# A change to a kernel

A Trainium2 kernel in Tile. Each change is traced through the code before it is run; then its result is given, and at the end why.

## The inputs

From the reference program:

~~~python
D_MODEL = 1024
BATCH = 1
SEQ = 1024
DEPTH = 2
CTX_LEN = 256
GRID_W = 64
N_MIXERS = 3
MIXER_POOL = 0
MIXER_ATTN = 1
MIXER_RET = 2
POOL_WINDOWS = (2, 4, 8, 16)
POOL_GROUP = D_MODEL // 4
ATTN_HEADS = 8
ATTN_KV_HEADS = 2
ATTN_HEAD_DIM = D_MODEL // ATTN_HEADS
ATTN_GROUP = ATTN_HEADS // ATTN_KV_HEADS
Q_BLOCK = 128
ROPE_THETA = 10000.0
RET_HEADS = 4
RET_DK = D_MODEL // RET_HEADS
RET_DV = 2 * D_MODEL // RET_HEADS
RET_CHUNK = 128
D_FF = 2816
CONV_WIDTH = 3
EPS = 1e-6
kernel_name = 'hybrid_pool_gqa_retention_convffn_dit'
_drawn_inputs = setup_inputs
def setup_inputs(seed: int = 0) -> dict:
    key = jax.random.key(seed)
    ks = jax.random.split(key, 22)
    n_pool, n_attn, n_ret = _layer_counts()
    d = D_MODEL
    def nrm(k, shape):
        return jax.random.normal(k, shape, jnp.float32)
    def w(k, shape, fan_in, gain=1.0):
        return nrm(k, shape) * (gain * fan_in ** -0.5)
    def ones_noise(k, shape):
        return 1.0 + 0.05 * nrm(k, shape)
    decay_base = jnp.asarray(np.log(2.0 ** (5 + np.arange(RET_HEADS)) - 1.0).astype(np.float32))
    return {
        'x': nrm(ks[0], (BATCH, SEQ, d)),
        'c': nrm(ks[1], (BATCH, d)),
        'ctx': nrm(ks[2], (BATCH, CTX_LEN, d)),
        'c_ctx': nrm(ks[3], (d,)),
        'ada_w': w(ks[4], (DEPTH, d, 6 * d), d, 0.5),
        'ada_b': 0.01 * nrm(ks[5], (DEPTH, 6 * d)),
        'norm_w': ones_noise(ks[6], (DEPTH, 2, d)),
        'pool_w': w(ks[7], (n_pool, 4, POOL_GROUP, POOL_GROUP), POOL_GROUP),
        'pool_b': 0.01 * nrm(ks[8], (n_pool, d)),
        'pool_scale': ones_noise(ks[9], (n_pool, d)),
        'attn_w_qkv': w(ks[10], (n_attn, d, (ATTN_HEADS + 2 * ATTN_KV_HEADS) * ATTN_HEAD_DIM), d),
        'attn_q_gain': ones_noise(ks[11], (n_attn, ATTN_HEAD_DIM)),
        'attn_k_gain': ones_noise(ks[12], (n_attn, ATTN_HEAD_DIM)),
        'attn_w_o': w(ks[13], (n_attn, ATTN_HEADS * ATTN_HEAD_DIM, d), ATTN_HEADS * ATTN_HEAD_DIM),
        'ret_w_in': w(ks[14], (n_ret, d, 2 * RET_HEADS * RET_DK + 2 * RET_HEADS * RET_DV), d),
        'ret_decay_logit': decay_base[None, None, :] + 0.1 * nrm(ks[15], (n_ret, 2, RET_HEADS)),
        'ret_gn_w': ones_noise(ks[16], (n_ret, RET_HEADS * RET_DV)),
        'ret_w_out': w(ks[17], (n_ret, RET_HEADS * RET_DV, d), RET_HEADS * RET_DV),
        'ffn_w_up': w(ks[18], (DEPTH, d, 2 * D_FF), d),
        'ffn_conv_w': w(ks[19], (DEPTH, CONV_WIDTH, 2 * D_FF), CONV_WIDTH),
        'ffn_conv_b': 0.01 * nrm(ks[20], (DEPTH, 2 * D_FF)),
        'ffn_w_down': w(ks[21], (DEPTH, D_FF, d), D_FF),
    }
def setup_inputs(seed=0):
    import zlib
    import numpy as np
    out = dict(_drawn_inputs(seed))
    spreads = {}
    factors = {'ctx': 8.0,
     'c_ctx': 3.441,
     'ada_b': 3.839,
     'pool_b': 8.0,
     'pool_scale': 3.914,
     'attn_q_gain': 8.0,
     'attn_k_gain': 8.0,
     'ffn_conv_b': 8.0}
    for name, (base, spread) in spreads.items():
        noise = np.random.default_rng([zlib.crc32(name.encode()), seed]).standard_normal(out[name].shape)
        drawn = base * np.exp(spread * noise) if base else spread * noise
        out[name] = __import__('jax').numpy.asarray(drawn.astype(out[name].dtype))
    for name, factor in factors.items():
        out[name] = (out[name] * factor).astype(out[name].dtype)
    return out
~~~

## The kernel

This version passes the check below. Parts that the changes do not touch are left out, as marked.

~~~python
from contextlib import ExitStack
import numpy as np
import concourse.bass as bass
import concourse.tile as tile
from concourse import mybir
from concourse.masks import make_identity
from concourse._compat import with_exitstack
F32 = mybir.dt.float32
F32R = mybir.dt.float32r
AF = mybir.ActivationFunctionType
ALU = mybir.AluOpType
AX = mybir.AxisListType
PSUM = bass.MemoryType.PSUM
DRAM = bass.MemoryType.DRAM
P = 128
D = 1024
KT = D // P
LAT = 1024
CTX = 256
TOK = LAT + CTX
NT = TOK // P
NLT = LAT // P
DFF = 2816
NJ = DFF // P
# ... lines 25 to 47 left out
def _band_table():
# ... lines 49 to 51 left out
    for g, w in enumerate(WINDOWS):
# ... lines 53 to 63 left out
@with_exitstack
def backbone(ctx: ExitStack, tc: tile.TileContext, io, out: bass.AP):
    nc = tc.nc
    x_in = io["x"].rearrange("b s d -> (b s) d")
    ctx_in = io["ctx"].rearrange("b s d -> (b s) d")
    ada_w = io["ada_w"]
# ... lines 70 to 76 stand in the diff
    cp = ctx.enter_context(tc.tile_pool(name="const", bufs=1))
    pp = ctx.enter_context(tc.tile_pool(name="psum", bufs=1, space=PSUM))
    ident = cp.tile([P, P], F32, name="ident")
    ones = cp.tile([P, 2, 32], F32, name="ones")
    c_t = cp.tile([P, KT, 32], F32, name="c_t")
    cols = cp.tile([P, 160], F32, name="cols")
    conv = [cp.tile([P, 4, 2 * NJ], F32, name=f"conv{l}") for l in range(2)]
# ... lines 84 to 93 left out
    def at(kb, *shape, r=False):
        n, o = int(np.prod(shape)), int(round(kb * 1024))
        key = o, n, r
        if key not in placed:
            placed[key] = nc.alloc_sbuf_tensor_at(
                f"a{o}_{n}{'r' if r else ''}", [P, n], F32R if r else F32, offset=arena0 + o).ap()
        v = placed[key]
        if len(shape) == 2:
            v = v.rearrange("p (a b) -> p a b", b=shape[1])
        elif len(shape) == 3:
            v = v.rearrange("p (a b c) -> p a b c", b=shape[1], c=shape[2])
        return v
    class Ring:
        def __init__(self, items):
            self.items, self.n = list(items), 0
        def __call__(self):
            self.n += 1
            return self.items[(self.n - 1) % len(self.items)]
    def bank(b):
        return psum[:, b * 512 : (b + 1) * 512]
    tm_lat, tm_ctx = at(TM, NLT, D), at(TM + 4 * NLT, NT - NLT, D)
    def tm(i, *cut):
        v = tm_lat[:, i] if i < NLT else tm_ctx[:, i - NLT]
        return v[:, cut[0] : cut[1]] if cut else v
# ... lines 118 to 125 left out
    def split(hi, lo, src, lo_eng=None):
        nc.scalar.copy(hi, src)
        (lo_eng or nc.gpsimd).tensor_tensor(out=lo, in0=src, in1=hi.bitcast(F32), op=ALU.subtract)
    def mm3(ps, lh, ll, rh, rl, first, last, shared=False):
        nc.tensor.matmul(ps, lh, rh, start=first, stop=False, skip_group_check=shared)
        nc.tensor.matmul(ps, lh, rl, start=False, stop=False, skip_group_check=shared)
        nc.tensor.matmul(ps, ll, rh, start=False, stop=last, skip_group_check=shared)
# ... lines 133 to 145 left out
        for fn in fns:
            todo.append((t, len(todo), fn))
    raw = Ring(at(160 + 4 * q, D) for q in range(4))
# ... lines 149 to 174 left out
    def row_mm(ps, src, s, first, groups=range(4)):
# ... lines 176 to 178 left out
    for i in range(NT):
        src = x_in[i * P : (i + 1) * P] if i < NLT else ctx_in[(i - NLT) * P : (i - NLT + 1) * P]
# ... lines 181 to 190 left out
        for dst, src, c in ((gateb, io["ada_b"], 2 * D), (gates, io["pool_scale"], 0), (poolb, io["pool_b"], 0)):
# ... lines 192 to 210 left out
        while loads and loads[0][0] in used:
            loads.pop(0)[1]()
    def queue_ada(n, kb):
        def fn():
# ... lines 215 to 298 left out
    def window(kt, o, n):
# ... lines 300 to 302 left out
        tiles = list(range(o // P, (o + n) // P))
        tiles += [i for i in (tiles[0] - 1, tiles[-1] + 1) if so <= i * P < so + sn]
        parts = []
        for i in tiles:
            first = i * P - w // 2 + 1
# ... lines 308 to 314 left out
        hi, lo = (d[:, o : o + n] for d in dts[kt])
        split(hi, lo, ps[:, 0:n], nc.vector)
    def fold_scale(s, kt):
        g, b = divmod(kt, 2)
        hi, lo, a = pwl[s][0][:, g, b], pwl[s][1][:, g, b], mod[:, 0, 1, s, kt : kt + 1]
# ... lines 320 to 328 left out
        row_parts(x, at(141, 256, r=True), at(142, 256), gate_t)
# ... lines 330 to 333 left out
    def mix(i):
        s = int(i >= NLT)
        ps = pairs()
        for g in range(4):
            for b in range(2):
                hi, lo = (d[:, i * P : (i + 1) * P] for d in dts[2 * g + b])
# ... lines 340 to 368 left out
        row_parts(x, at(129, 256, r=True), at(130, 256), bias_t)
# ... lines 370 to 388 left out
    slots = 2 * (raw_kb + (96, 100, 104, 108)) + 2 * (raw_kb + (104, 108, 112, 116)) + 2 * raw_kb
# ... lines 390 to 444 left out
    h2 = {0: (at(0, KT, 512, r=True), at(16, KT, 512, r=True)),
          512: (at(32, KT, 512, r=True), at(48, KT, 512, r=True)),
          LAT: (at(64, KT, CTX, r=True), at(72, KT, CTX, r=True))}
    hfr = Ring(at(120 + q, CTX) for q in range(4))
    T3 = 0.648
    def hl(kb, *shape):
        n = int(np.prod(shape)) / 256
        return at(kb, *shape, r=True), at(kb + n, *shape, r=True)
    def play(pe, acts):
        acts = sorted(acts, key=lambda a: a[0])
        t = n = 0
        for dur, fn in pe:
            while n < len(acts) and acts[n][0] <= t + 1e-6:
                acts[n][1]()
                n += 1
            fn()
            t += dur
        for _, fn in acts[n:]:
# ... lines 463 to 468 stand in the diff
    w_up0 = io["ffn_w_up"][0].rearrange("(k p) f -> p k f", p=P)
    feat0 = {0: at(176, KT, 512), 512: at(192, KT, 512)}
    flo0 = {0: at(176, KT, 512, r=True), 512: at(192, KT, 512, r=True)}
    t_f32 = (feat0[0][:, :HK], feat0[512][:, HK:], feat0[512][:, :HK], feat0[0][:, HK:])
    t_sp = [(at(o, HK, 512, r=True), lo) for o, lo in
            zip((136, 104, 144, 96), (flo0[0][:, :HK], flo0[512][:, HK:], flo0[512][:, :HK], flo0[0][:, HK:]))]
# ... lines 475 to 485 stand in the diff
    cs_early = at(112, LAT), at(116, LAT)
    wr0 = {}
    def w0_load(j):
        for part in range(2):
            wr0[j, part] = at(raw_kb[2 * (j % 2) + part], KT, P)
            c = part * DFF + j * P
            nc.sync.dma_start(wr0[j, part], w_up0[:, :, c : c + P])
    def w0_make(j, op):
        g, v = wr0[j, 0], wr0[j, 1]
        a11, a12, a21, a22 = g[:, :HK], g[:, HK:], v[:, :HK], v[:, HK:]
        def tt(o, x, y, f):
            nc.gpsimd.tensor_tensor(out=o, in0=x, in1=y, op=f)
        src = {"a11": a11, "a12": a12, "a21": a21, "a22": a22, "s1": sfa, "s2": sfb, "s3": sfa, "s4": sfb}[op]
        if op == "s2":
            tt(sfa, a21, a22, ALU.add)
            tt(sfb, sfa, a11, ALU.subtract)
        elif op == "s3":
            tt(sfa, a11, a21, ALU.subtract)
        elif op == "s4":
            tt(sfb, a12, sfb, ALU.subtract)
        split(*place[j, op], src)
    STEP = {1: "a11", 2: "a12", 3: "s4", 4: "a22", 5: "s1", 6: "s2", 7: "s3", "Ga": "a11", "Gb": "a12", "Va": "a21", "Vb": "a22"}
# ... lines 508 to 514 left out
    def step0(j, p):
        wh, wl = place[j, STEP[p]]
# ... lines 517 to 523 left out
        def mm(k):
            mm3(ps, wh[:, k], wl[:, k], xhi[:, k], xlo[:, k], first and not k, last_ and k == HK - 1, True)
        return [(T3 * n / 512, lambda k=k: mm(k)) for k in range(HK)]
    def plain0(j, half, o):
        ps = bank(((0, 4), (2, 6))[j][half] + o // 512)
        def mm(k):
            wh, wl = place[j, PLAIN[2 * half + k // HK]]
            mm3(ps, wh[:, k % HK], wl[:, k % HK], h2[o][0][:, k], h2[o][1][:, k], not k, k == KT - 1)
        return [(T3, lambda k=k: mm(k)) for k in range(KT)]
    def plus(out_, ps, other):
        nc.vector.tensor_tensor(out=out_, in0=ps, in1=other, op=ALU.add)
    def conv_ops(l, j, half, dst, src, n):
# ... lines 536 to 538 left out
        def tap(t):
            d = t - 1
            lo, hi = max(0, -d), min(n, n - d)
# ... lines 542 to 576 left out
    def queue_up(j):
        for p in range(2):
            def fn(p=p):
# ... lines 580 to 596 left out
    for _, _, fn in sorted(todo, key=lambda e: e[:2]):
        fn()
    def turn_h2(o, kt, pt):
# ... lines 600 to 605 left out
        hi, lo = (h[:, kt] for h in h2[o])
# ... lines 607 to 618 left out
    def t0_subs(q):
        b11, b21 = feat0[0][:, q], feat0[0][:, HK + q]
        b12, b22 = feat0[512][:, q], feat0[512][:, HK + q]
# ... lines 622 to 632 left out
    pe, end, use = turns[:3], {}, {}
    rest = turns[3:]
    def put(items, j=None, p=None, every=0, also=()):
# ... lines 636 to 660 left out
    for half in range(2):
        put(plain0(0, half, 512))
    end0 = span(pe) + 0.05
    for half in range(2):
# ... lines 665 to 669 left out
    order += [(last, p) for p in (1, 6, 2, "Ga", "Gb", 5, 7, "Va", "Vb", 3, 4)]
    for j, p in order:
        put(step0(j, p), j, p)
    acts = [(1, lambda: rstd_of(4, NLT))] + [(2, lambda i=i: norm2(i, i > 5)) for i in range(4, NLT)]
    acts += [(t_man, lambda: ctx.enter_context(tc.manual_schedule()))]
    acts += [(t_lat + 0.01 * q, lambda q=q: t0_subs(q)) for q in range(HK)]
    acts += [(t_lat + 2 + n, lambda m=m: t0_hi(m)) for n, m in enumerate((1, 0, 2, 3))]
    acts += [(t_lat + 6 + n, lambda m=m: t0_lo(m)) for n, m in enumerate((1, 0, 2, 3))]
    for j, t in ((0, end0), (1, end1)):
        acts += ctx_acts(j, end[j, "Gb"], end[j, "Vb"]) + lat_acts(j, t - 0.7 + 1.3 * j, t - 0.7, t + 4 + 6 * j, 3.8 + 4.5 * j)
    acts += [(t_raw + 0.1 * n, lambda op=op: w0_make(1, op)) for n, op in enumerate(PLAIN)]
    t_made = 0
    for j in range(2, NJ):
        if j < last:
            acts.append((max(t_made, use[j, "a11"][0] - 9) + 0.01, lambda j=j: w0_load(j + 1)))
        for n, op in enumerate(OPS):
            old = [e for e in use if place[e] is place[j, op] and e[0] < j]
            t = max([use[e][1] for e in old] + [use[j, op][0] - 9, t_made + 0.02, end0 + (5 if n > 1 else 0) if j == 2 else 0])
            t_made = t
            acts.append((t, lambda j=j, op=op: w0_make(j, op)))
# ... lines 690 to 749 stand in the diff
    ada_list = [(u, k) for u in range(6) for k in range(KT)]
    ADA0 = 3 * KT
    small = Ring((None,))
    def acc_of(u, s):
        return accs[2 * u + s if u < 2 else 0 if u == 2 else 4]
    def ada_row1(n):
        return arow[n >= ADA0][n % 2]
    def ada_load(n):
        u, k = ada_list[n]
        nc.sync.dma_start(ada_row1(n), ada_w[1, k * P : (k + 1) * P, u * D : (u + 1) * D])
    def ada_op(n):
        u, k = ada_list[n]
        streams = 2 if u < 2 else 1
        def op(s):
            acc, cc, wt = acc_of(u, s), c_t[:, k, s : s + 1], ada_row1(n)
            if n < ADA0 and k == 0:
                nc.vector.tensor_scalar(out=acc, in0=wt, scalar1=cc, scalar2=None, op0=ALU.mult)
            elif n < ADA0:
                nc.vector.scalar_tensor_tensor(out=acc, in0=wt, scalar=cc, in1=acc, op0=ALU.mult, op1=ALU.add)
# ... lines 769 to 775 left out
    def ada_reduce(u):
        streams = 2 if u < 2 else 1
        av = [acc_of(u, s) for s in range(streams)]
        row = av[0][:, 0:256] if u < 3 else at(136, 256)
        bias = adab[1][:, u * 8 : u * 8 + 8].rearrange("p (j b) -> p b j", b=2)
        def add_up():
            ps = small()[:, 0:256]
            for s, acc in enumerate(av):
                for j in range(4):
                    nc.tensor.matmul(
                        ps[32 * j : 32 * j + 32], ones[:, s], acc[:, j * 256 : (j + 1) * 256],
                        start=s == 0, stop=s == streams - 1, tile_position=(0, 32 * j))
            nc.vector.tensor_copy(row, ps)
        def turn():
            ptv = turned_rows(row, small())
            for s in range(streams):
                nc.vector.tensor_tensor(out=mod[:, 1, u, s].rearrange("p (j b) -> p b j", b=2), in0=ptv[:, :, :, s],
                                        in1=bias, op=ALU.add)
            if u in (1, 4):
                scale_cols(1, u // 3, streams)
        r = [add_up, turn]
        if u in rows:
            r.append(lambda: to_row(mod[:, 1, u, 0], 1, rows[u], small(), av[0][:, 256 : 256 + P] if u < 3 else at(147, P)))
        return r
# ... lines 800 to 812 left out
    def wq_load(cg, q):
        wt = (wq_raw if cg == 2 else raw)().rearrange("p (k f) -> p k f", k=2)
        nc.sync.dma_start(wt, w_qkv[:, 2 * q : 2 * q + 2, cg * 512 : (cg + 1) * 512])
        wraws[cg, q] = wt
    def wq_split(cg, q, eng=None):
        hi, lo = (w[:, 2 * q : 2 * q + 2] for w in wq[cg])
        split(hi, lo, wraws.pop((cg, q)), eng)
# ... lines 820 to 822 left out
        nc.scalar.activation(xh, tm(i), AF.Square, accum_out=st[:, 0, i : i + 1])
# ... lines 824 to 826 left out
        nc.scalar.activation(xh, tm(i), AF.Copy, scale=st[:, 2, i : i + 1])
    def turn_half(i, l, sub, hf, xh, f, pt, on_act=False):
# ... lines 829 to 831 left out
        for q in range(4):
# ... lines 833 to 837 left out
            else:
                nc.vector.tensor_scalar(out=o, in0=pt[:, q * P : (q + 1) * P], scalar1=sc, scalar2=sh,
                                        op0=ALU.mult, op1=ALU.add)
    def turn_tile(i, l, sub, xh, f, hi, lo, banks, on_act=False):
        for hf in range(2):
            turn_half(i, l, sub, hf, xh, f, banks(), on_act)
        split(hi, lo, f.rearrange("p (k t) -> p k t", k=KT))
    def prep_a(i):
        if i < NLT:
            nc.sync.dma_start(x2_d[i * P : (i + 1) * P], tm(i))
        norm_a(i, xh_)
    def rope_in(i):
        nc.sync.dma_start(css[i % 2].rearrange("p a b -> p (a b)"), io["rope"][i * P : (i + 1) * P])
    def prep_s(i):
        norm_b(i, xh_)
    def prep_b(i, hf, pt, on_act=False):
        turn_half(i, 1, 0, hf, xh_, xf_, pt, on_act)
        if hf:
# ... lines 856 to 862 stand in the diff
        qk = qks[i % 2]
        ps = []
        def mm(k):
            if not k:
                ps.append(mmb() if bank_ is None else bank_)
            mm3(ps[0], hh[:, k], hlo[:, k], wh[:, k], wl[:, k], k == 0, k == KT - 1)
        def evac():
            if cg < 2:
                nc.scalar.copy(qk[:, 4 * cg : 4 * cg + 4].rearrange("p h d -> p (h d)"), ps[0])
            else:
                nc.scalar.copy(qk[:, HEADS:NH].rearrange("p h d -> p (h d)"), ps[0][:, 0:256])
                nc.scalar.copy(vlat[:, i] if i < NLT else vc[:, i - NLT], ps[0][:, 256:512])
        return [(T3, lambda k=k: mm(k)) for k in range(KT)] + [(0, evac)]
    def shape_qk(i, which, part):
        lat = i < NLT
# ... lines 878 to 880 left out
        qv, tmp = qk[:, h0:h1], (qtmp7 if i == NLT - 1 and which == "q" else qtmp)[:, h0:h1]
# ... lines 882 to 897 left out
    def rope_ops(i, which):
# ... lines 899 to 910 left out
        def sines():
            eng.tensor_tensor(out=tv[:, 0], in0=x1b, in1=sinv, op=ALU.mult)
            dve.tensor_tensor(out=tv[:, 1], in0=x2b, in1=sinv, op=ALU.mult)
        def step(x, y, op):
            return lambda: dve.tensor_tensor(out=x, in0=x, in1=y, op=op)
        return [sines, step(x2b, cosv, ALU.mult), step(x1b, cosv, ALU.mult),
                step(x1b, tv[:, 1], ALU.subtract), step(x2b, tv[:, 0], ALU.add)]
    def turn_q(i, banks, halves=(0, 1)):
        for hf in halves:
# ... lines 920 to 922 left out
            nc.scalar.copy(tm(i, hf * 512, (hf + 1) * 512), pt)
    def turn_k(i, pt=None):
        pt = tp() if pt is None else pt
        for q in range(KVH):
            nc.tensor.transpose(pt[:, q * P : (q + 1) * P], qks[i % 2][:, HEADS + q], ident)
        kv_ = pt[:, 0 : KVH * P].rearrange("p (h t) -> p h t", h=KVH)
        split(kth[:, :, i * P : (i + 1) * P], ktl[:, :, i * P : (i + 1) * P], kv_, nc.vector)
    nc.vector.tensor_scalar(out=gain[:, 0], in0=gain[:, 0], scalar1=HD ** -0.5, scalar2=None, op0=ALU.mult)
# ... lines 931 to 1000 stand in the diff
        if i > 1:
            body += [(0.9, lambda i=i: turn_q(i - 2, tp))]
        if i == 0:
            body.insert(5, (0.2, lambda: turn_k(8)))
        if i == 1:
            body.insert(5, (0.2, lambda: turn_k(0)))
        body += prep_items(i + 1, tp) + project(i, 0)
        if i == 0:
            body += [(0.2, lambda: turn_k(9))]
        body += project(i, 1)
        acts += [(base + 16, lambda i=i: rope_in(i + 1))]
        acts += shape_acts(i, "k", base + (7.5 if i else 5.45), base + 9.5, base + 10)
        if i + 2 < NLT:
            acts += [(base + 7.2, lambda i=i: prep_a(i + 2)), (base + 10.5, lambda i=i: prep_s(i + 2))]
        end = base + span(body)
        acts += shape_acts(i, "q", *(end + 0.1, end + 1.5, end + (13 if i < NLT - 2 else 14)))
# ... lines 1017 to 1034 left out
    def score(u, h):
# ... lines 1036 to 1038 left out
        parts = ((0, 512), (512, 512), (1024, 256)) if par == 0 else ((256, 512), (768, 512), (0, 256))
# ... lines 1040 to 1106 left out
    NTOT = NU * NT
    small.items = ptb.items
# ... lines 1109 to 1115 left out
    slots = [n for n in range(NT, NTOT) if n % NT in (4, 8)]
# ... lines 1117 to 1122 left out
        for m, fn in enumerate(sums):
# ... lines 1124 to 1128 left out
    side.update((n, lambda k=k: v_split(k, nc.vector)) for n, k in ((2, 4), (3, 6)))
# ... lines 1130 to 1154 left out
        for fn in extra.get(n, ()):
# ... lines 1156 to 1162 left out
    mmb = Ring(bank(b) for b in (0, 1, 2, 3))
    tp = Ring(bank(b) for b in (4, 5, 6, 7))
# ... lines 1165 to 1174 left out
    def turn3(i):
# ... lines 1176 to 1178 left out
        hi, lo = (h[:, :, (i % 4) * P : (i % 4 + 1) * P] for h in h3[i // 4 * 512])
# ... lines 1180 to 1185 left out
    HK = KT // 2
    g_d = [dram.tile([P, LAT], F32, name=f"g_d{j}") for j in range(NJ)]
    sg_d = [dram.tile([2, P, LAT], F32, name=f"sg_d{f}") for f in range(NJ // 2)]
    tw_d = [dram.tile([2, P, D], F32, name=f"tw_d{f}") for f in range(NJ // 2)]
# ... lines 1190 to 1218 left out
    def w_sums(j):
        g, v = wraw[j, 0], wraw[j, 1]
        sf = sf_of(j)
        a11, a12, a21, a22 = g[:, :HK], g[:, HK:], v[:, :HK], v[:, HK:]
# ... lines 1223 to 1227 left out
        (hi, lo), src = (gate_of(j), wraw[j, 0]) if which == 5 else (
            sums_of(j)[which], sf_of(j)[which] if which < 4 else wraw[j, 1][:, HK:])
# ... lines 1230 to 1239 left out
    def product(j, p):
        gw = gate_of(j)
        wh, wl = {1: tuple(w[:, :HK] for w in gw), 2: tuple(w[:, HK:] for w in gw), 3: sums_of(j)[3],
                  4: sums_of(j)[4], 5: sums_of(j)[0], 6: sums_of(j)[1], 7: sums_of(j)[2]}[p]
        xhi, xlo = xs[p]
        ps, first = bank(banks_of(j)[p]), p in (1, 6, 3, 7)
        def mm(k):
            mm3(ps, wh[:, k], wl[:, k], xhi[:, k], xlo[:, k], first and not k, k == HK - 1, True)
        return [(T3, lambda k=k: mm(k)) for k in range(HK)]
    def plain(half, o):
        wh, wl = (gate_early[0], value_early)[half]
# ... lines 1251 to 1253 left out
    def plus(out_, ps, other):
        nc.vector.tensor_tensor(out=out_, in0=ps, in1=other, op=ALU.add)
    def up_acts(j, end):
# ... lines 1257 to 1259 left out
        def ident(half):
            f = half * NJ + j
            src = psum[:, b[1] * 512 : (b[1] + 2) * 512] if half == 0 else psum[:, 4 * 512 : 6 * 512]
            nc.scalar.activation(cs1[half], src, AF.Identity, scale=cv[:, 1, f : f + 1], bias=cv[:, 3, f : f + 1])
        def tap(half, t):
# ... lines 1265 to 1267 left out
            lo, hi = max(0, -d), min(LAT, LAT - d)
# ... lines 1269 to 1280 left out
        if not j:
            fns, t = [fn for _, fn in conv_of(0, 0, 0)], end[0, "value"]
# ... lines 1283 to 1295 left out
    def t_op(m, part, eng):
        q = slice(0, 3) if part == 0 else slice(3, 4)
        view = [t.rearrange("p k (q t) -> p q k t", t=P)[:, q] for t in tfs]
        b11, b12 = feat[:, 0:4, :HK][:, q], feat[:, 4:8, :HK][:, q]
        b21, b22 = feat[:, 0:4, HK:][:, q], feat[:, 4:8, HK:][:, q]
# ... lines 1301 to 1330 left out
    for fn in w_sums(1)[2:]:
# ... lines 1332 to 1334 left out
    end = {}
    pe = plain(0, 0) + product(1, 1)
    pe.insert(10, (0.9, lambda: turn3(NLT - 1)))
    end[1, 1] = span(pe)
    pe += plain(1, 0)
    pe += product(1, 2)
    end[1, 2] = span(pe)
# ... lines 1342 to 1347 left out
        end[j, p] = span(pe)
    acts = [(2, lambda: w_split(1, 1)), (4, lambda: t_op(0, 0, nc.vector)), (8, lambda: w_split(1, 2))]
# ... lines 1350 to 1354 left out
    acts += [(19 + 0.1 * n, lambda m=m, q=q: t_hi(m, q)) for n, (m, q) in enumerate(((2, 0), (2, 1), (3, 0), (3, 1)))]
    acts += [(end[1, 6] + 0.1, lambda: t_lo(2, nc.vector)), (end[1, 6] + 0.2, lambda: t_lo(3, nc.vector))]
    for j in range(NJ):
        acts += up_acts(j, end)
    for j in range(2, NJ):
        t = end[j - 2, 4]
        acts += [(t + 0.1, lambda j=j: w_load(j + 1))] if j + 1 < NJ else []
        if j < 4:
            for q in range(4):
                acts.append((t + (5.05 + 0.6 * (q - 2) if j == 2 and q > 1 else 0.3 + 0.01 * q), lambda j=j, q=q: w_sums(j)[q]()))
            for q, which in enumerate((5, 1, 0, 2, 3, 4)):
                if j > 2 or q:
                    acts.append((t + 4.4 + 0.6 * q, lambda j=j, which=which: w_split(j, which)))
        else:
            hi, lo = ([lambda j=j, w=w, h=h: split_parts(j, w)[h]() for w in range(6)] for h in range(2))
            sums = [lambda j=j, q=q: w_sums(j)[q]() for q in range(4)]
            tg, tn = end[j - 1, 6] + 0.3, end[j, 1]
            acts += [(t - 1.4, hi[5]), (t - 0.5, lo[5]), (t + 0.06, hi[4]), (t + 0.07, lo[4]),
# ... lines 1373 to 1421 stand in the diff
    g_sp = Ring(hl(o, HC) for o in (20, 100, 136, 196, 56, 60, 36))
    p1_s, u2_s, u3_s = at(0, 4, HC), at(8, 4, HC), at(112, 4, HC)
    x_in3, stage = Ring(at(64 + 2 * q, HC) for q in range(8)), Ring(at(80 + 2 * q, HC) for q in range(8))
    dn_raw, dn = {}, {}
    def dn_load(n):
        if n < len(seq):
            p, f = seq[n]
            w, u = wd_raw(), g_raw()
            nc.sync.dma_start(w, W_AT[p](f))
            nc.sync.dma_start(u, G_AT[p](f))
            dn_raw[n] = w, u
    def dn_split(n):
        if n < len(seq):
            w, u = dn_raw.pop(n)
            ws, gs = wd_sp(), g_sp()
            split(*gs, u, nc.vector)
            split(*ws, w)
            dn[n] = ws, gs
    def dn_mm(n, a):
        (wh, wl), (gh, gl) = dn[n]
# ... lines 1442 to 1450 left out
    def dn_out(a, half, row, other=None):
        i = 4 * row + a
        ps, o, g2 = bank(BANKS[{(0, 0): 2, (1, 1): 5, (1, 0): 4}[row, half]][a]), stage(), g2r[:, half * HC : (half + 1) * HC]
# ... lines 1454 to 1474 left out
    AHEAD, TAIL = 3, 4
# ... lines 1476 to 1511 left out
def kernel(**inputs):
# ... lines 1513 to 1518 left out
    arrays, io = {}, {}
    for name, a in given.items():
        arrays[f"in_{name}_dram"] = a
        io[name] = nc.dram_tensor(f"in_{name}_dram", a.shape, mybir.dt.from_np(a.dtype), kind="ExternalInput").ap()
# ... lines 1523 to 1527 left out
~~~

## The check

Each version is built for the chip and then run in the instruction-level simulator with its race detector on. The run must end, and the outputs must be finite and agree with the reference within bounds. A version can fail by a data race, a semaphore race, a deadlock, NaN or inf, wrong values, a read of memory that it has not written, or a refusal by the build. The simulator fills memory that was never written with NaN and refuses most reads of bytes that still belong to an earlier tile. Tile gives a tile its slot at its first write; tiles of one tag take their slots in the order in which the code first writes them, while other ready work may be reordered; a deadlock over slots is found when the kernel is built.

## Change 1, to the kernel above

~~~diff
--- before.py
+++ after.py
@@ -70,7 +70,9 @@
     dram = ctx.enter_context(tc.tile_pool(name="dram", bufs=1, space=DRAM))
     x1_d = dram.tile([TOK, D], F32, name="x1_d")
     x2_d = dram.tile([LAT, D], F32, name="x2_d")
-    g0_d = dram.tile([NJ, P, TOK], F32, name="g0_d")
+    g0_d = [dram.tile([P, TOK], F32, name=f"g0_d{j}") for j in range(NJ)]
+    sg0_d = [dram.tile([2, P, LAT], F32, name=f"sg0_d{f}") for f in range(NJ // 2)]
+    tw0_d = [dram.tile([2, P, D], F32, name=f"tw0_d{f}") for f in range(NJ // 2)]
     row_d = dram.tile([4, D], F32, name="row_d")
     nc.alloc_sbuf_tensor("arena", [P, HEAP * 256], F32)
     arena0 = nc.sbuf_base - HEAP * 1024
@@ -463,6 +465,25 @@
             fn()
     def span(pe):
         return sum(d for d, _ in pe)
+    NH2, HC = NJ // 2, 512
+    def tt2(o, x, y, op):
+        return lambda: nc.vector.tensor_tensor(out=o, in0=x, in1=y, op=op)
+    def sums_load(src, dst):
+        nc.sync.dma_start(dst.rearrange("p a b -> p (a b)"), src)
+    def kept(dst, wa, wb):
+        return [lambda q=q, w=w: nc.sync.dma_start(dst[q], w.rearrange("p a b -> p (a b)")) for q, w in enumerate((wa, wb))]
+    def units_sums(dst, wa, wb, swap=False):
+        (a11, a21), (a12, a22) = ((w[:, swap], w[:, 1 - swap]) for w in (wa, wb))
+        return [tt2(a22, a21, a22, ALU.add), tt2(a21, a11, a21, ALU.subtract), tt2(a11, a22, a11, ALU.subtract),
+                tt2(a12, a12, a11, ALU.subtract)], kept(dst, wa, wb)
+    def weights_sums(dst, wa, wb):
+        b11, b12, b21, b22 = wa[:, 0], wa[:, 1], wb[:, 0], wb[:, 1]
+        return [tt2(b11, b12, b11, ALU.subtract), tt2(b12, b22, b12, ALU.subtract), tt2(b22, b22, b11, ALU.subtract),
+                tt2(b21, b21, b22, ALU.subtract)], kept(dst, wa, wb)
+    def side_sums(w_dn, g_d, tw_d, sg_d, swap):
+        r = [([w_dn[f], w_dn[f + NH2]], lambda wa, wb, f=f: weights_sums(tw_d[f], wa, wb)) for f in range(NH2)]
+        u = [([g_d[f][:, 0:LAT], g_d[f + NH2][:, 0:LAT]], lambda wa, wb, f=f: units_sums(sg_d[f], wa, wb, swap)) for f in range(NH2)]
+        return r[:-1] + u + r[-1:]
     HK = KT // 2
     last = NJ - 1
     co = LAT
@@ -475,11 +496,12 @@
     def half_of(o, q):
         return tuple(h[:, q * HK : (q + 1) * HK] for h in h2[o])
     x0 = {1: half_of(0, 0), 2: half_of(0, 1), 3: half_of(512, 1), 5: t_sp[0], 6: t_sp[1], 7: t_sp[2], 4: t_sp[3]}
-    slots = [(at(o, HK, P, r=True), at(o + 2, HK, P, r=True)) for o in (152, 156, 208, 212, 80, 84, 88, 92, 120, 124, 112, 116)]
+    slots = [(at(o, HK, P, r=True), at(o + 2, HK, P, r=True)) for o in (152, 156, 80, 84, 88, 92, 120, 124, 208, 212)]
+    sum0 = at(112, 2, HC), at(116, 2, HC)
     PLAIN = ("a11", "a12", "a21", "a22")
     OPS = ("a11", "s2", "a12", "s1", "s3", "s4", "a21", "a22")
     place = {(j, op): slots[4 * j + n] for j in range(2) for n, op in enumerate(PLAIN)}
-    place.update({(j, op): slots[(8 * (j - 1) + n) % 12] for j in range(2, NJ) for n, op in enumerate(OPS)})
+    place.update({(j, op): slots[(8 * (j - 2) + n) % 10] for j in range(2, NJ) for n, op in enumerate(OPS)})
     sfa, sfb = at(128, HK, P), at(130, HK, P)
     s1c0, vsum0, rsum0 = [at(52, 512), at(132, 512)], at(48, 512), at(50, 512)
     cs0, csc = (at(32, LAT), at(36, LAT)), (at(134, CTX), at(135, CTX))
@@ -690,60 +712,92 @@
         made_at = {**(made_at if j > 2 else {}), j: t_made}
     for j in range(2, NJ):
         acts += up0_acts(j, end)
-    GROUPS0 = ((8, 9, 0, 1), (2, 3, 4), (5, 6, 7))
-    BANKS0 = {8: (0, 1), 9: (6, 7), 0: (2, 3), 1: (4, 5), 2: (0, 1), 3: (6, 7), 4: (2, 3), 5: (4, 5), 6: (0, 1), 7: (6, 7)}
-    seq0 = [(g, f) for g in range(len(GROUPS0)) for f in range(NJ)]
-    wd0 = Ring((at(a, D, r=True), at(b, D, r=True)) for a, b in ((80, 84), (88, 92), (124, 112), (116, 132)))
-    g0_raw = Ring(at(o, 512) for o in (108, 110, 144, 146))
-    g0_sp = Ring(hl(o, 512) for o in (120, 137, 64, 68))
-    x0_in = Ring(at(o, D) for o in (76, 128))
+    w_dn0 = io["ffn_w_down"][0].rearrange("(f p) c -> f p c", p=P)
+    sums0 = side_sums(w_dn0, g0_d, tw0_d, sg0_d, True)
+    def sums0_acts(n, t_load, t_make, gap, t_keep):
+        rows_, make = sums0[n]
+        fns, stores = make(*sum0)
+        r = [(t_load + 0.01 * q, lambda r=r, w=w: sums_load(r, w)) for q, (r, w) in enumerate(zip(rows_, sum0))]
+        return r + [(t_make + gap * m, fn) for m, fn in enumerate(fns)] + [(t_keep + 0.1 * q, fn) for q, fn in enumerate(stores)]
+    for j in range(3, NJ):
+        acts += sums0_acts(j - 3, end[j - 1, 7] + 0.1, end[j, 6] + 0.15, 0.01, end[j, 6] + 7)
+    PRODUCTS = (1, 6, 2, 7, 5, 4, 3)
+    BX, BY = (0, 1, 6, 7), (2, 3, 4, 5)
+    BANKS0 = {p: BY if p in (1, 2, 5, 3) else BX for p in PRODUCTS}
+    seq0 = [("ctx", f) for f in range(NJ)] + [(p, f) for p in PRODUCTS for f in range(NH2)]
+    def units_at(g_d, sg_d, first):
+        h = [slice(o, o + HC) for o in (first, HC - first)]
+        k = [slice(HC * (q ^ (first > 0)), HC * (q ^ (first > 0)) + HC) for q in range(2)]
+        return {1: lambda f: g_d[f][:, h[0]], 2: lambda f: g_d[f + NH2][:, h[0]], 4: lambda f: g_d[f + NH2][:, h[1]],
+                6: lambda f: sg_d[f][0][:, k[0]], 7: lambda f: sg_d[f][0][:, k[1]],
+                3: lambda f: sg_d[f][1][:, k[0]], 5: lambda f: sg_d[f][1][:, k[1]]}
+    def weights_at(w_dn, tw_d):
+        a, b = slice(0, HC), slice(HC, D)
+        return {1: lambda f: w_dn[f][:, a], 2: lambda f: w_dn[f + NH2][:, a], 3: lambda f: w_dn[f + NH2][:, b],
+                5: lambda f: tw_d[f][0][:, a], 7: lambda f: tw_d[f][0][:, b],
+                4: lambda f: tw_d[f][1][:, a], 6: lambda f: tw_d[f][1][:, b]}
+    G0_AT, W0_AT = units_at(g0_d, sg0_d, HC), weights_at(w_dn0, tw0_d)
+    wdc = Ring((at(a, D, r=True), at(b, D, r=True)) for a, b in ((152, 156), (80, 84), (88, 92), (120, 124)))
+    gdc_raw = Ring(at(108 + q, CTX) for q in range(4))
+    gdc = Ring(hl(136 + 2 * q, CTX) for q in range(4))
+    wgd0 = Ring((hl(a, HC), hl(b, HC)) for a, b in ((64, 68), (112, 116), (88, 92), (120, 124), (80, 84)))
+    x0_in, t0_out = Ring(at(o, HC) for o in (76, 78, 128, 130)), Ring(at(o, HC) for o in (142, 144))
     g2rows = [at(72, D), at(56, D)]
-    dw_raw, dg_raw, d0 = {}, {}, {}
-    def d0_wload(n):
+    d0_raw, d0 = {}, {}
+    def d0_load(n):
         if n < len(seq0):
-            dw_raw[n] = raw()
-            nc.sync.dma_start(dw_raw[n], io["ffn_w_down"][0, seq0[n][1] * P : (seq0[n][1] + 1) * P])
-    def d0_gload(n):
-        if n < len(seq0):
-            g, f = seq0[n]
-            tiles = GROUPS0[g]
-            dg_raw[n] = g0_raw()[:, 0 : len(tiles) * P]
-            a = 0
-            while a < len(tiles):
-                m = 1
-                while a + m < len(tiles) and tiles[a + m] == tiles[a] + m:
-                    m += 1
-                nc.sync.dma_start(dg_raw[n][:, a * P : (a + m) * P], g0_d[f][:, tiles[a] * P : (tiles[a] + m) * P])
-                a += m
+            p, f = seq0[n]
+            r = raw()
+            if p == "ctx":
+                d0_raw[n] = r, gdc_raw()
+                nc.sync.dma_start(r, w_dn0[f])
+                nc.sync.dma_start(d0_raw[n][1], g0_d[f][:, LAT:TOK])
+            else:
+                d0_raw[n] = r[:, 0:HC], r[:, HC:D]
+                nc.sync.dma_start(d0_raw[n][0], W0_AT[p](f))
+                nc.sync.dma_start(d0_raw[n][1], G0_AT[p](f))
     def d0_split(n):
         if n < len(seq0):
-            w, u = dw_raw.pop(n), dg_raw.pop(n)
-            ws, gs = wd0(), tuple(x[:, 0 : u.shape[1]] for x in g0_sp())
+            w, u = d0_raw.pop(n)
+            ws, gs = (wdc(), gdc()) if seq0[n][0] == "ctx" else wgd0()
             split(*gs, u, nc.vector)
             split(*ws, w)
             d0[n] = ws, gs
     def d0_next(n):
         d0_split(n)
-        d0_wload(n + 4)
-        d0_gload(n + 4)
-    def d0_items(n, a):
-        g, f = seq0[n]
-        i = GROUPS0[g][a]
-        def mm(half):
+        d0_load(n + 4)
+    def d0_item(n, a):
+        p, f = seq0[n]
+        def mm():
             (wh, wl), (gh, gl) = d0[n]
-            c = half * 512
-            mm3(bank(BANKS0[i][half]), gh[:, a * P : (a + 1) * P], gl[:, a * P : (a + 1) * P], wh[:, c : c + 512],
-                wl[:, c : c + 512], f == 0, f == last)
-        return [(T3, lambda half=half: mm(half)) for half in range(2)]
+            if p == "ctx":
+                t, c = a // 2 * P, a % 2 * HC
+                mm3(bank(BX[a]), gh[:, t : t + P], gl[:, t : t + P], wh[:, c : c + HC], wl[:, c : c + HC], f == 0, f == last, True)
+            else:
+                mm3(bank(BANKS0[p][a]), gh[:, a * P : (a + 1) * P], gl[:, a * P : (a + 1) * P], wh, wl,
+                    p in (1, 6, 5) and f == 0, f == NH2 - 1, True)
+        return (T3, mm)
     xin0 = {}
-    def x0_get(i):
-        xin0[i] = x0_in()
-        nc.sync.dma_start(xin0[i], x1_d[i * P : (i + 1) * P])
-    def d0_out(i, half):
-        c = half * 512
-        v = tm(i, c, c + 512)
-        nc.vector.tensor_tensor(out=v, in0=bank(BANKS0[i][half]), in1=g2rows[int(i >= NLT)][:, c : c + 512], op=ALU.mult)
-        nc.vector.tensor_tensor(out=v, in0=v, in1=xin0[i][:, c : c + 512], op=ALU.add)
+    def x0_get(i, half):
+        xin0[i, half] = x0_in()
+        nc.sync.dma_start(xin0[i, half], x1_d[i * P : (i + 1) * P, half * HC : (half + 1) * HC])
+    def cut0(i, half):
+        return tm(i, half * HC, (half + 1) * HC), g2rows[int(i >= NLT)][:, half * HC : (half + 1) * HC]
+    def d0_out(i, half, b, add=False):
+        v, g2 = cut0(i, half)
+        if add:
+            nc.vector.tensor_tensor(out=v, in0=bank(b), in1=v, op=ALU.add)
+        nc.vector.tensor_tensor(out=v, in0=v if add else bank(b), in1=g2, op=ALU.mult)
+        nc.vector.tensor_tensor(out=v, in0=v, in1=xin0[i, half], op=ALU.add)
+    def u20_out(i):
+        v, g2 = cut0(i, 1)
+        nc.vector.tensor_tensor(out=v, in0=v, in1=g2, op=ALU.mult)
+        nc.vector.tensor_tensor(out=v, in0=v, in1=xin0[i, 1], op=ALU.add)
+    def last0_out(a):
+        v, g2 = cut0(4 + a, 1)
+        o = t0_out()
+        nc.vector.tensor_tensor(out=o, in0=bank(BANKS0[3][a]), in1=g2, op=ALU.mult)
+        nc.vector.tensor_tensor(out=v, in0=v, in1=o, op=ALU.add)
     rows = {2: 2, 5: 3}
     accs = [at(32 + 4 * s, D) for s in range(4)] + [at(92, D)]
     arow = [[at(o + 4 * q, D) for q in range(2)] for o in (48, 84)]
@@ -856,7 +910,7 @@
             split(*h1s[i % 2], xf_.rearrange("p (k t) -> p k t", k=KT), None if i else nc.vector)
     def prep_items(i, banks, on_act=False):
         return [(0.45, lambda hf=hf: prep_b(i, hf, banks(), on_act)) for hf in range(2)]
-    mmb = Ring(bank(b) for b in (4, 0, 1, 2, 3))
+    mmb = Ring(bank(b) for b in (2, 3, 4, 0, 1))
     def project(i, cg, bank_=None):
         hh, hlo = h1s[i % 2]
         wh, wl = wq[cg]
@@ -931,70 +985,77 @@
     def shape_acts(i, which, *times):
         return [(t, lambda p=p: shape_qk(i, which, p)) for p, t in enumerate(times[: 3 if i < NLT else 2])]
     base = span(pe)
-    acts += [(made_at[last - 1] + 0.01 + 0.01 * n, lambda n=n: d0_wload(n)) for n in range(2)]
-    acts += [(made_at[last] + 0.01 + 0.01 * n, lambda n=n: d0_wload(n)) for n in (2, 3)]
-    acts += [(end[last, 6] + 0.01 * n, lambda n=n: d0_gload(n)) for n in range(2)]
-    acts += [(end[last, 7] + 0.01 * n, lambda n=n: d0_gload(n)) for n in (2, 3)]
+    acts += [(made_at[last - 1] + 0.01 + 0.01 * n, lambda n=n: d0_load(n)) for n in range(2)]
+    acts += [(made_at[last] + 0.01 + 0.01 * n, lambda n=n: d0_load(n)) for n in (2, 3)]
     t = max(end[last, 7] + 0.1, made_at[last] + 0.1)
     acts += [(t + 1.5 * n, lambda n=n: d0_next(n)) for n in range(2)]
     raw.n = 0
     acts += [(base + 0.3, lambda: row_in(g2rows[1], 1)), (base + 0.2, lambda: row_in(g2rows[0], 0))]
     acts += [(base + 8 + q, lambda q=q: ada_load(q)) for q in range(2)]
-    outs0 = [i for tiles in GROUPS0 for i in tiles]
-    acts += [(base + 60 + n, lambda i=i: x0_get(i)) for n, i in enumerate(outs0[:2])]
     ada_ops = {u: [op for n, e in enumerate(ada_list) if e[0] == u for op in ada_op(n)] for u in range(6)}
-    starts = {}
-    def out_acts(i, t):
-        n = outs0.index(i)
-        r = [(t + 0.05 + 0.01 * half, lambda half=half: d0_out(i, half)) for half in range(2)]
-        return r + ([(t + 0.08, lambda: x0_get(outs0[n + 2]))] if n + 2 < NT else [])
-    t23 = Ring((bank(2), bank(3)))
-    tp = Ring(bank(b) for b in (5, 6, 7))
-    for g, tiles in enumerate(GROUPS0):
-        m, n0 = len(tiles), g * NJ
-        end_f = NJ - (4 if g == 2 else 2)
-        starts[g] = span(pe)
-        for f in range(end_f):
-            n = n0 + f
-            acts.append((span(pe) + 2.7 * (n == 1), lambda n=n: d0_next(n + 2)))
-            if g == 2 and f == end_f - 1:
-                acts.append((span(pe) + 0.01, lambda n=n: d0_next(n + 3)))
-            if n == 0:
-                continue
-            for a in range(m):
-                for q in ((0, 1) if n == 1 else (n,)):
-                    pe += d0_items(q, a)
-        if g == 2:
-            tail = span(pe)
-            acts.append((tail, lambda: d0_next(n0 + NJ - 1)))
-            pe += prep_items(8, t23)
-            p82, p92 = project(8, 2, bank(2)), project(9, 2, bank(3))
-            between = [p82 + prep_items(9, t23), p92 + prep_items(0, t23), []]
-        else:
-            for f in range(end_f, NJ):
-                acts.append((span(pe) + 1.4 * (f - end_f), lambda n=n0 + f: d0_next(n + 2)))
-        for a, i in enumerate(tiles):
-            for f in range(end_f, NJ):
-                pe += d0_items(n0 + f, a)
-            acts += out_acts(i, span(pe))
-            if g == 2:
-                pe += between[a]
-    ta, tb, tc_ = starts[0], starts[1], starts[2]
+    t01 = Ring((bank(0), bank(1)))
+    tp = Ring(bank(b) for b in (6, 7, 5))
+    TAIL, ahead_, ndone = 4, 2, {}
+    tail_n = len(seq0) - TAIL
+    for n, (p, f) in enumerate(seq0[:tail_n]):
+        t = span(pe)
+        acts.append((t + 2.7 * (n == 1), lambda k=n + ahead_: d0_next(k)))
+        if n in (NJ - 1, tail_n - 3):
+            acts.append((t + 1.3, lambda k=n + ahead_ + 1: d0_next(k)))
+            ahead_ += 1
+        if n == tail_n - 2:
+            pe += prep_items(8, t01)
+        if n == 1:
+            pe += [d0_item(q, a) for a2 in range(2) for q in range(2) for a in (2 * a2, 2 * a2 + 1)]
+        elif n:
+            pe += [d0_item(n, a) for a in range(4)]
+        if f == (last if p == "ctx" else NH2 - 1):
+            ndone[p] = span(pe)
+    pe += prep_items(9, t01)
+    tail = span(pe)
+    between = [project(8, 2, bank(6)) + prep_items(0, t01), project(9, 2, bank(7)), [], []]
+    for a in range(4):
+        pe += [d0_item(n, a) for n in range(tail_n, len(seq0))]
+        acts.append((span(pe) + 0.05, lambda a=a: last0_out(a)))
+        pe += between[a]
+    for q in range(4):
+        i, half = 8 + q // 2, q % 2
+        acts += [(ndone["ctx"] - 8, lambda i=i, half=half: x0_get(i, half)),
+                 (ndone["ctx"] + 0.05 + 2.6 * q, lambda i=i, half=half, b=BX[q]: d0_out(i, half, b))]
+    for a in range(4):
+        lo, hi, d = a, 4 + a, 2.6 * a + 0.05
+        acts += [
+            (ndone[1] + 0.05, lambda a=a, lo=lo: nc.scalar.copy(tm(lo, 0, HC), bank(BANKS0[1][a]))),
+            (ndone[6] + d, lambda a=a, lo=lo, hi=hi: plus(tm(hi, HC, D), bank(BANKS0[6][a]), tm(lo, 0, HC))),
+            (ndone[2] - 8, lambda hi=hi: x0_get(hi, 0)),
+            (ndone[2] + d, lambda a=a, hi=hi: d0_out(hi, 0, BANKS0[2][a])),
+            (ndone[7] + d, lambda a=a, lo=lo: plus(tm(lo, HC, D), bank(BANKS0[7][a]), tm(lo, 0, HC))),
+            (ndone[2] + 14, lambda hi=hi: x0_get(hi, 1)),
+            (ndone[2] + 18.5 + d / 2, lambda hi=hi: u20_out(hi)),
+            (ndone[5] - 8, lambda lo=lo: x0_get(lo, 1)),
+            (ndone[5] + d, lambda a=a, lo=lo: d0_out(lo, 1, BANKS0[5][a], True)),
+            (ndone[4] - 8, lambda lo=lo: x0_get(lo, 0)),
+            (ndone[4] + 0.05 + 1.9 * a, lambda a=a, lo=lo: d0_out(lo, 0, BANKS0[4][a], True)),
+        ]
+    for n in range(3):
+        t = base + 2 + 15 * n
+        acts += sums0_acts(NJ - 3 + n, t, t + 5, 1.3, t + 11)
+    acts += [(base + 8 + 4.4 * n, op) for n, op in enumerate(op for u in range(2) for op in ada_ops[u])]
+    acts += [(ndone[7] + 3 + 5.5 * n, op) for n, op in enumerate(ada_ops[2])]
     small.n = 0
-    acts += [(ta + 8 + 4.5 * n, op) for n, op in enumerate(op for u in range(3) for op in ada_ops[u])]
-    acts += [(tb + 3, lambda: setattr(small, "items", [bank(4), bank(5)]))]
-    acts += [(tc_ + 3, lambda: setattr(small, "items", [bank(2), bank(3)]))]
-    for u, t in enumerate((tb + 12, tb + 60, tc_ + 10)):
-        acts += [(t + 9 * n, fn) for n, fn in enumerate(ada_reduce(u))]
-    acts += [(tc_ + 5 + 0.1 * q, lambda q=q: wq_load(2, q)) for q in range(4)]
-    acts += [(tc_ + 18 + 10 * q, lambda q=q: wq_split(2, q)) for q in range(4)]
-    acts += [(tail - 7, lambda: prep_a(8)), (tail - 3.5, lambda: prep_s(8)), (tail + 1.2, lambda: prep_a(9)), (tail + 4, lambda: prep_s(9)),
-             (tail + 12.5, lambda: prep_a(0)), (tail + 15, lambda: prep_s(0)), (tail + 24, lambda: prep_a(1)), (tail + 27, lambda: prep_s(1))]
-    acts += [(tail + 1 + 0.1 * q, lambda q=q: wq_load(0, q)) for q in range(4)]
-    acts += [(tail + 7 + 4 * q, lambda q=q: (wq_split(0, q), wq_load(1, q))) for q in range(4)]
+    acts += [(ndone[2] + 10.5, lambda: setattr(small, "items", [bank(2), bank(3)]))]
+    acts += [(ndone[4] + 2, lambda: setattr(small, "items", [bank(0), bank(1)]))]
+    for u, t in enumerate((ndone[2] + 11, ndone[2] + 13, ndone[4] + 9)):
+        acts += [(t + 4.5 * n, fn) for n, fn in enumerate(ada_reduce(u))]
+    acts += [(ndone[5] + 2 + 0.1 * q, lambda q=q: wq_load(2, q)) for q in range(4)]
+    acts += [(ndone[5] + 14.5 + 8 * q, lambda q=q: wq_split(2, q)) for q in range(4)]
+    acts += [(tail - 13, lambda: prep_a(8)), (tail - 10, lambda: prep_s(8)), (tail - 5, lambda: prep_a(9)), (tail - 3, lambda: prep_s(9)),
+             (tail + 1, lambda: prep_a(0)), (tail + 4, lambda: prep_s(0)), (tail + 13, lambda: prep_a(1)), (tail + 17, lambda: prep_s(1))]
+    acts += [(tail + 0.1 * q, lambda q=q: wq_load(0, q)) for q in range(4)]
+    acts += [(tail + 4.5 + 3.6 * q, lambda q=q: (wq_split(0, q), wq_load(1, q))) for q in range(4)]
     base = span(pe)
     acts += [(base + 0.5 + 1.5 * q, lambda q=q: wq_split(1, q, nc.vector if q % 2 else None)) for q in range(4)]
-    acts += shape_acts(8, "k", tail + 13, tail + 15.5, 0) + [(base - 3, lambda: rope_in(0))]
+    acts += shape_acts(8, "k", tail + 9.5, tail + 12, 0) + [(base - 3, lambda: rope_in(0))]
     acts += shape_acts(9, "k", base + 0.3, base + 2, 0)
     for i in range(NLT - 1):
         body = project(i, 2)
@@ -1373,49 +1434,26 @@
                      (tg, sums[0]), (tg + 1.3, hi[0]), (tg + 1.31, sums[1]), (tg + 2.6, hi[1]), (tg + 2.61, lo[0]),
                      (tg + 3.9, lo[1]), (tg + 5.2, sums[2]), (tg + 6.5, sums[3]),
                      (tn + 0.05, hi[2]), (tn + 0.06, hi[3]), (tn + 0.07, lo[2]), (tn + 0.08, lo[3])]
-    NH2, HC = NJ // 2, 512
     w_dn = io["ffn_w_down"][1].rearrange("(f p) c -> f p c", p=P)
     sum_a, sum_b = at(184, 2, HC), at(204, 2, HC)
-    G_AT = {1: lambda f: g_d[f][:, 0:HC], 2: lambda f: g_d[f + NH2][:, 0:HC], 4: lambda f: g_d[f + NH2][:, HC:LAT],
-            3: lambda f: sg_d[f][1][:, 0:HC], 5: lambda f: sg_d[f][1][:, HC:LAT],
-            6: lambda f: sg_d[f][0][:, 0:HC], 7: lambda f: sg_d[f][0][:, HC:LAT]}
-    W_AT = {1: lambda f: w_dn[f][:, 0:HC], 2: lambda f: w_dn[f + NH2][:, 0:HC], 3: lambda f: w_dn[f + NH2][:, HC:D],
-            5: lambda f: tw_d[f][0][:, 0:HC], 7: lambda f: tw_d[f][0][:, HC:D],
-            4: lambda f: tw_d[f][1][:, 0:HC], 6: lambda f: tw_d[f][1][:, HC:D]}
-    def tt2(o, x, y, op):
-        return lambda: nc.vector.tensor_tensor(out=o, in0=x, in1=y, op=op)
-    def sums_load(src, dst):
-        nc.sync.dma_start(dst.rearrange("p a b -> p (a b)"), src)
-    def kept(dst, wa, wb):
-        return [lambda q=q, w=w: nc.sync.dma_start(dst[q], w.rearrange("p a b -> p (a b)")) for q, w in enumerate((wa, wb))]
-    def units_sums(f, wa, wb):
-        a11, a21, a12, a22 = wa[:, 0], wa[:, 1], wb[:, 0], wb[:, 1]
-        return [tt2(a22, a21, a22, ALU.add), tt2(a21, a11, a21, ALU.subtract), tt2(a11, a22, a11, ALU.subtract),
-                tt2(a12, a12, a11, ALU.subtract)], kept(sg_d[f], wa, wb)
-    def weights_sums(f, wa, wb):
-        b11, b12, b21, b22 = wa[:, 0], wa[:, 1], wb[:, 0], wb[:, 1]
-        return [tt2(b11, b12, b11, ALU.subtract), tt2(b12, b22, b12, ALU.subtract), tt2(b22, b22, b11, ALU.subtract),
-                tt2(b21, b21, b22, ALU.subtract)], kept(tw_d[f], wa, wb)
+    G_AT, W_AT = units_at(g_d, sg_d, 0), weights_at(w_dn, tw_d)
     base = span(pe)
-    side_sums = [(w_dn, weights_sums, f) for f in range(NH2 - 1)] + [(g_d, units_sums, f) for f in range(NH2)]
-    side_sums.append((w_dn, weights_sums, NH2 - 1))
+    sums1 = side_sums(w_dn, g_d, tw_d, sg_d, False)
     for j in range(3, NJ):
-        src, make, f = side_sums[j - 3]
-        fns, stores = make(f, sum_a, sum_b)
+        rows_, make = sums1[j - 3]
+        fns, stores = make(sum_a, sum_b)
         t = end[j, 6] + 0.02
-        acts += [(end[j - 1, 7] + 0.1 + 0.01 * q, lambda src=src, f=f, q=q, w=w: sums_load(src[f + q * NH2], w))
-                 for q, w in enumerate((sum_a, sum_b))]
+        acts += [(end[j - 1, 7] + 0.1 + 0.01 * q, lambda r=r, w=w: sums_load(r, w)) for q, (r, w) in enumerate(zip(rows_, (sum_a, sum_b)))]
         acts += [(t + 0.01 * m, fn) for m, fn in enumerate(fns)] + [(t + 3 + 0.1 * q, fn) for q, fn in enumerate(stores)]
     for n, m in enumerate((2, 0, 1)):
-        src, make, f = side_sums[NJ - 3 + m]
+        rows_, make = sums1[NJ - 3 + m]
         wab = [at(o, 2, HC) for o in ((64, 68), (72, 76), (80, 84))[n]]
         t = (base - 4.5, base - 4.4, base + 10)[n]
-        acts += [(t + 0.01 * q, lambda src=src, f=f, q=q, w=wab[q]: sums_load(src[f + q * NH2], w)) for q in range(2)]
-        fns, stores = make(f, *wab)
+        acts += [(t + 0.01 * q, lambda r=r, w=w: sums_load(r, w)) for q, (r, w) in enumerate(zip(rows_, wab))]
+        fns, stores = make(*wab)
         t = base + (8.2, 13.8, 20.2)[n]
         acts += [(t + 1.36 * q, fn) for q, fn in enumerate(fns)] + [(t + 5.5 + 0.1 * q, fn) for q, fn in enumerate(stores)]
-    PRODUCTS = (1, 6, 2, 7, 5, 4, 3)
-    BANKS = {p: (0, 1, 6, 7) if p in (1, 2, 5, 3) else (2, 3, 4, 5) for p in PRODUCTS}
+    BANKS = {p: BX if p in (1, 2, 5, 3) else BY for p in PRODUCTS}
     seq = [(p, f) for p in PRODUCTS for f in range(NH2)]
     wd_raw, g_raw = (Ring(at(o + 2 * q, HC) for q in range(4)) for o in (168, 208))
     wd_sp = Ring(hl(o, HC) for o in (16, 96, 104, 48, 52, 32))
~~~

### Trace

1. The hunks, in order.
- H1: `g0_d` becomes 22 DRAM tiles; `sg0_d` and `tw0_d` are new, 11 each.
- H2: the sum helpers move up and gain `swap`; `side_sums` lists 10 weight pairs, 11 unit pairs, 1 weight pair.
- H3: `slots` shrinks from 12 to 10; `sum0` takes KiB 112–120; `place` becomes `(8*(j-2)+n) % 10`.
- H4: layer-0 down-projection becomes 22 "ctx" steps plus seven products of 11 steps; new rings `wdc`, `gdc_raw`, `gdc`, `wgd0`, `x0_in`, `t0_out`; banks `BX`, `BY`.
- H5: `mmb` order becomes 2, 3, 4, 0, 1.
- H6: new schedule for loads, evacuations, `ada_reduce`, `wq_*`, `prep_*`; `t01`, `tp`.
- H7: layer 1 reuses the shared helpers.

2. Algebra with `swap=True`. `a11` = `g[f][:,512:1024]`, `a21` = `g[f][:,0:512]`, likewise `a12`, `a22` from `g[f+11]`. After `units_sums`: `a22`=S1, `a21`=S3, `a11`=S2, `a12`=S4. Stored: `sg[0]` = (S3, S2), `sg[1]` = (S1, S4). In `units_at` with `first=512`, `h` = (512:1024, 0:512) and `k[0]` = 512:1024, `k[1]` = 0:512. So 6→S2, 7→S3, 3→S4, 5→S1, 1→a11, 2→a12, 4→a22. Weights: `tw[0]` = (B12−B11, B22−B12), and `tw[1]` = (B21−T2, T2) with T2 = B22−B12+B11. These are Winograd's factors, with T4 negated. With `first=0`, H7's tables equal the removed ones.

3. Accumulation. "Row 1" is tokens 512–1023 (`hi`), "row 2" is `lo`. BY holds P1 (start), then P2 added, giving C11 → `tm(hi,0:512)`. BX holds P6 (start), then +P7, then +P4. BY holds P5 (start), then +P3.
- `tm(lo,0)` = P1 at `ndone[1]`; `tm(hi,1)` = P6+P1; `tm(lo,1)` = P6+P7+P1.
- C22 = P1+P6+P7+P5 through `d0_out(lo,1,..,True)`.
- C21 = BX(P6+P7+P4)+P1 through `d0_out(lo,0,..,True)`.
- C12 = (P1+P6)·g2+x from `u20_out`, plus (P5+P3)·g2 from `last0_out`.
All four blocks match the reference product.

4. Are banks read before the next product writes them? One item lasts 0.648, one step 2.592, one product 28.5. Each bank set rests for one whole product after its `ndone`, and the evacuations end by `+7.85`. P1 uses BY while the ctx results leave BX by `ndone["ctx"]+7.85`. No product writes a bank ahead of its read in program order.

5. Do the borrowed banks destroy a live sum? `small` becomes banks 2, 3 at `ndone[2]+10.5`, after C11 left at +7.85. Reductions run at +11, +13, +15.5, +17.5, while P7 runs on BX; P5 restarts BY with `start` at +28.5. BX is read at `ndone[4]+0.05+1.9a`: banks 0 and 1 at +0.05 and +1.95, banks 6 and 7 by +5.75. `ada_reduce(2)` runs at +9, +13.5, +18 on banks 0, 1. `tail_n` = 99−4 = 95 and P3 starts at n=88, so `prep_items(8)` comes at n=93, +12.96, and `tail` is at +18.14+1.8 = +19.94. Banks 0 and 1 are shared in turn by whole write-then-read closures, except `project`, which uses banks 6, 7. None of these touches BY, so P5+P3 survives.

6. `mmb` begins with banks 2, 3, 4. `last0_out(a)` is queued at span+0.05; for a=3 (bank 5) that is `base+0.05`. The first `project(0,2)` matmul is issued at `base` into bank 2, already read at a=0. Bank 4 was read at a=2's end. `tp` starts 6, 7, 5, so bank 5 comes third, well after +0.05. These banks are free when taken.

7. Ring `x0_in` has four entries. Ctx: four gets at −8, reads by +7.85. `ndone[2]−8`: four gets, last read at `ndone[2]+7.85`. `ndone[2]+14`: four gets, read at +18.5 to +22.4. `ndone[5]−8` = `ndone[2]+49`, reads by `ndone[5]+7.85`; `ndone[4]−8` = `ndone[5]+20.5`. Each group is consumed before the next load. `u20_out` follows the `plus` at `ndone[6]`.

8. Split rings. `wdc`/`gdc` have four entries at look-ahead 2. At n=1, `d0_next(2)` is issued at `base` and `d0_next(3)` at +2.7, which fills entries 2, 3 while steps 0, 1 read 0, 1. `d0_next(4)` comes at n=2, after both. At n=21 the look-ahead becomes 3. `wgd0` entries: split 22 (64–72) at n=20, 23 (112–120) at n=21, 24 (88–96) at n=21+1.3. `wdc` entry for step 21 is 21%4 = 1 (80–88), for step 20 entry 0; entry 2 (88–96) served step 18, finished. Split 25 (120–128) at n=22, split 26 (80–88) at n=23, after step 21. With five entries the look-ahead of 3 is safe. At n=92 it becomes 4: `d0_next(96)` at +1.3 overwrites the entry of step 91; n=93 splits 97 over 92; n=94 splits 98 over 93. Steps 94–98 occupy five distinct entries.

9. `sum0` (112–120) against `wgd0` entry 1. The last sums run at `base+32`, adds through +40.9, stores at +43.1; split 23 is at about `base+54`. The three late sums are spaced 15 apart, each stored at +11. Sums 19, 20 are `units` f=9, 10 and need `g0_d[20]`, `g0_d[21]`; they load at `base+2` and `base+17`. In the loop, j=13 loads `units` f=0 (`g0_d[0]`, `g0_d[11]`) at `end[12,7]`, the same offset layer 1 uses. The store times in `up0_acts` are left out. `cs_early` also sits at 112–120; the first sums load is at `end[2,7]`.

10. Names over shared bytes: `sum0` = `at(112,2,HC)` has key (112 KiB, 1024, False), the same tensor as `cs_early[0]`. `t0_out` at 142–146 is written by `last0_out` before its read. `gdc` covers 136–144 and `gdc_raw` 108–112; `d0_load(0)` now writes 108 at `made_at[20]`, and `t_sp[1]` hi covers `at(104,HK,512)`, 4·512·4 B = 8 KiB, 104–112.

11. Is `t_sp[1]` still live then? It is `x0[6]`, read by `step0(j,6)` for every j. The old code held `g0_raw` (108, 110) back until `end[last,6]`, and (144, 146) until `end[last,7]`. The new line is `made_at[last-1]+0.01 ... d0_load(n)`, with `gdc_raw` entries at 108, 109, then 110, 111 at `made_at[last]`. `made_at[20]` is the time the last operand of j=20 is made, which precedes its use, and so precedes the whole of j=21, whose order is `(1, 6, 2, ...)`. The DMA `dma_start(d0_raw[n][1], g0_d[f][:, LAT:TOK])` is therefore issued before `step0(21,6)`. Offsets 108–112 are k=2 and k=3 of the hi part, provided `t_sp`'s printed offsets `(136, 104, 144, 96)` hold: m=1 → 104. So 108–110, slice k=2, is overwritten with ctx gate values under another tensor name, and `mm3` then reads `xhi[:, 2]` of tensor `a106496_2048r`.

12. The bytes at 108 KiB now belong to the `at(108, CTX)` tensor while the matmul reads them under the `t_sp[1]` name. If ordered, the read takes another tile's data; if the two names are not linked, the DMA and the matmul race. How the builder links aliased names is left out; the arena's constant reuse across names implies that they are ordered by program position.

13. Remaining places. The 10-slot ring waits on `old` uses through `place[e] is place[j, op]`. New vector operands have one PSUM input each.

14. Forecast. The overlap of step 11 is certain on every schedule and comes before all down-projection work. Product 6 of j=21 will read bytes that `d0_load` has already refilled under another name. The likeliest first report is a read of another tile's data; wrong values in layer 0's units, or a race, are the alternatives.

Verdict before the run: it reads memory that it has not written, or goes out of bounds (chance of passing: 6 in 100).

### Result

The version read memory that it had not written, or went out of bounds.

~~~text
RuntimeError: Attempt to read data for sbuf tensor a106496_2048r_254 (id: 107) accessed memory that's potentially conflicting with
  - a110592_256_1167 (line 100, id: 154)
  - a111616_256_1168 (line 100, id: 155)
~~~

## Trying a fix

Step 11 found this fault. `a106496_2048r` is the high half of `t_sp[1]` at 104 KiB, the operand of product 6; `a110592_256` and `a111616_256` are `gdc_raw` entries 0 and 1 at 108 and 109 KiB, which `d0_load(0)` and `d0_load(1)` fill too early, from `made_at[last-1]`.

~~~diff
--- before.py
+++ after.py
@@ -986,6 +986,6 @@
         return [(t, lambda p=p: shape_qk(i, which, p)) for p, t in enumerate(times[: 3 if i < NLT else 2])]
     base = span(pe)
-    acts += [(made_at[last - 1] + 0.01 + 0.01 * n, lambda n=n: d0_load(n)) for n in range(2)]
-    acts += [(made_at[last] + 0.01 + 0.01 * n, lambda n=n: d0_load(n)) for n in (2, 3)]
+    acts += [(max(made_at[last - 1], end[last, 6]) + 0.01 + 0.01 * n, lambda n=n: d0_load(n)) for n in range(2)]
+    acts += [(max(made_at[last], end[last, 6]) + 0.01 + 0.01 * n, lambda n=n: d0_load(n)) for n in (2, 3)]
     t = max(end[last, 7] + 0.1, made_at[last] + 0.1)
     acts += [(t + 1.5 * n, lambda n=n: d0_next(n)) for n in range(2)]
~~~

All four first loads now follow the last product 6, which frees 104 to 112 KiB, and also the weight operands that free their `raw` entries. They keep their order and still precede `d0_next(0)`, which waits for `end[last, 7] + 0.1` and `made_at[last] + 0.1`. No byte or semaphore is added. The risk is a second fault hidden behind this stop: the new rings and bank schedule of the down-projection rest partly on left-out lines. Chance of passing: 73 in 100.

The patched version passed the check.

The run confirms that the refused read is gone and that no fault hidden behind it stops the simulated kernel; it was not run on a chip. The patch cures the fault, but adds more order than needed: the weight loads into `raw` for n = 0 and 1 are placed after `end[last, 6]` too, although only the gate loads touch 108–112. No run tested either changed line alone.

## Why change 1 failed

The deciding rule comes from the message and the check: most reads of bytes that another tensor has since taken are refused, this matmul's read among them. Before the change, `g0_raw` also had entries at 108 and 110, but its loads waited for `end[last, 6] + 0.01 * n`. The merge into `d0_load` gave the gate loads the weight loads' times. By the code a chip would be harmed too: `mm3` could multiply gate values in place of slice k = 2 of the operand (not run).

The trace in hindsight. Step 11 decided it, on step 10's extent of `t_sp[1]`: it set the new `made_at[last-1]` time against the removed `end[last,6]`. Step 8 is false in "At n=1, `d0_next(2)` is issued"; trip n=0 issues it, at `base`, and trip n=1 issues `d0_next(3)`. Step 11 is false in "for every j": `place` holds `s2`, the weights of product 6, only from j = 2 on, which leaves j = 21 as traced. Step 13 is false in "one PSUM input each": the operations of `tt2` and `u20_out` have none. Step 12 guessed how aliased names are ordered; the result settles that the report is a refused read, not a race. Step 9 rested on left-out store times in `up0_acts`; the patched version leaves those times as they were, so that doubt closes for the simulator.

To carry over. When two loads with separate issue times are merged into one function in a hand-placed SBUF arena, convert each destination offset to a byte range and compare the new issue time with the last read of the data that each overlapping tensor holds at that time.
